# A change to a kernel

A Trainium2 kernel in Tile. Each change is traced through the code before it is run; then its result is given, and at the end why.

## The inputs

From the reference program:

~~~python
D_MODEL = 1024
BATCH = 1
SEQ = 1024
DEPTH = 1
CHUNK = 64
N_MEM = 256
EPS = 1e-6
SB_HEADS = 8
SB_HEAD_DIM = 64
SB_WIDTH = SB_HEADS * SB_HEAD_DIM
SB_Q_BLOCK = 128
GDN_HEADS = 4
GDN_HEAD_DIM = 128
GDN_WIDTH = GDN_HEADS * GDN_HEAD_DIM
CONV_WIDTH = 4
X_HEADS = 4
X_HEAD_DIM = D_MODEL // X_HEADS
PEER_HEADS = 8
PEER_KEYS = 128
PEER_EXPERTS = PEER_KEYS * PEER_KEYS
PEER_TOPK = 16
PEER_QDIM = 256
PEER_TOKEN_BLOCK = 128
IN_SPLIT_SIZES = (SB_WIDTH, SB_WIDTH, SB_WIDTH, GDN_WIDTH, GDN_WIDTH, GDN_WIDTH, GDN_WIDTH,
                  GDN_HEADS, GDN_HEADS, D_MODEL, D_MODEL)
IN_COLS = 3 * SB_WIDTH + 4 * GDN_WIDTH + 2 * GDN_HEADS + 2 * D_MODEL
kernel_name = "hybrid_stickbreak_gdn_peer_block"
_drawn_inputs = setup_inputs
def setup_inputs(seed: int = 0) -> dict:
    key = jax.random.key(seed)
    ks = jax.random.split(key, 24)
    f32 = jnp.float32
    def nrm(k, shape, scale):
        return jax.random.normal(k, shape, f32) * scale
    def gain(k, shape):
        return 1.0 + 0.02 * jax.random.normal(k, shape, f32)
    L, D = DEPTH, D_MODEL
    a_log = jnp.log(jax.random.uniform(ks[5], (L, GDN_HEADS), f32, 1.0, 16.0))
    dt = jnp.exp(jax.random.uniform(ks[6], (L, GDN_HEADS), f32, math.log(1e-3), math.log(1e-1)))
    dt_bias = dt + jnp.log(-jnp.expm1(-dt))
    return {
        "x": nrm(ks[0], (BATCH, SEQ, D), 1.0),
        "mem": nrm(ks[1], (BATCH, N_MEM, D), 1.0),
        "g_mix": gain(ks[2], (L, D)),
        "w_in": nrm(ks[3], (L, D, IN_COLS), D ** -0.5),
        "gdn_conv": nrm(ks[4], (L, CONV_WIDTH, 3 * GDN_WIDTH), CONV_WIDTH ** -0.5),
        "gdn_a_log": a_log,
        "gdn_dt_bias": dt_bias,
        "gdn_norm_g": gain(ks[7], (L, GDN_HEAD_DIM)),
        "w_sb_up": nrm(ks[8], (L, SB_WIDTH, D), SB_WIDTH ** -0.5),
        "w_gdn_up": nrm(ks[9], (L, GDN_WIDTH, D), GDN_WIDTH ** -0.5),
        "w_mix_out": nrm(ks[10], (L, D, D), D ** -0.5),
        "g_cross": gain(ks[11], (L, D)),
        "g_mem": gain(ks[12], (L, D)),
        "w_cq": nrm(ks[13], (L, D, D), D ** -0.5),
        "w_ckv": nrm(ks[14], (L, D, 2 * D), D ** -0.5),
        "w_co": nrm(ks[15], (L, D, D), D ** -0.5),
        "g_peer": gain(ks[16], (L, D)),
        "w_pq": nrm(ks[17], (L, D, PEER_HEADS * PEER_QDIM), D ** -0.5),
        "peer_subkeys": nrm(ks[18], (L, PEER_HEADS, 2, PEER_KEYS, PEER_QDIM // 2), (PEER_QDIM // 2) ** -0.5),
        "peer_u": nrm(ks[19], (L, PEER_EXPERTS, D), D ** -0.5),
        "peer_v": nrm(ks[20], (L, PEER_EXPERTS, D), PEER_HEADS ** -0.5),
        "g_final": gain(ks[21], (D,)),
    }
def setup_inputs(seed=0):
    import zlib
    import numpy as np
    out = dict(_drawn_inputs(seed))
    spreads = {}
    factors = {'gdn_norm_g': 3.811, 'g_cross': 7.562, 'g_mem': 6.01, 'g_final': 7.535, 'g_peer': 8.0}
    for name, (base, spread) in spreads.items():
        noise = np.random.default_rng([zlib.crc32(name.encode()), seed]).standard_normal(out[name].shape)
        drawn = base * np.exp(spread * noise) if base else spread * noise
        out[name] = __import__('jax').numpy.asarray(drawn.astype(out[name].dtype))
    for name, factor in factors.items():
        out[name] = (out[name] * factor).astype(out[name].dtype)
    return out
~~~

## The kernel

This version passes the check below. Parts that the changes do not touch are left out, as marked.

~~~python
from contextlib import ExitStack
from itertools import chain as _chain
import concourse.bass as bass
import concourse.tile as tile
from concourse import mybir
from concourse._compat import with_exitstack
F32 = mybir.dt.float32
F32R = mybir.dt.float32r
BF = mybir.dt.bfloat16
I32 = mybir.dt.int32
U32 = mybir.dt.uint32
U16 = mybir.dt.uint16
AF = mybir.ActivationFunctionType
OP = mybir.AluOpType
AX = mybir.AxisListType
PSUM = bass.MemoryType.PSUM
DRAM = bass.MemoryType.DRAM
P = 128
D = 1024
# ... lines 20 to 26 stand in the diff
NSLOT = 128
NEG = -1e30
C_ID, C_SB, C_DEC, C_TRI, C_NONE, C_MEAN, C_ONE, C_HMEAN, C_CUM, C_PAIR, C_LT = range(11)
NCST = C_LT + 7
O_SB, O_G, O_Z, O_B, O_A, O_GS, O_GG = 0, 1536, 3072, 3584, 3588, 3592, 4616
@with_exitstack
def block_kernel(ctx: ExitStack, tc: tile.TileContext, x_t, mem_t, gains, cst, sel, eye, w_in, conv, a_log,
                 dt_bias, gdn_g, w_sb, w_gdn, w_mix, w_cq, w_ckv, w_co, w_pq, subk, peer_u, peer_v, peer_ut,
                 g_final, out):
    nc = tc.nc
    act, vec, pe, pool, sp = nc.scalar, nc.vector, nc.tensor, nc.gpsimd, nc.sync
    def open_pool(name, bufs=1, space=None, side=None, where=ctx):
        kw = {}
        if space is not None:
            kw["space"] = space
        if side is not None:
            kw["side"] = side
        return where.enter_context(tc.tile_pool(name=name, bufs=bufs, **kw))
    dram = open_pool("dram", space=DRAM)
    const = open_pool("const")
    wp = open_pool("wp", 2)
    gp = open_pool("gp", 1)
    pp = open_pool("pp", 2, PSUM)
    pz = open_pool("pz", 2, PSUM)
    pa = open_pool("pa", 2, PSUM)
    px = open_pool("px", 2, PSUM)
    def copy(o, i, scale=1.0):
        return act.activation(o, i, AF.Copy, scale=scale)
    def func(o, i, f, **kw):
        return act.activation(o, i, f, **kw)
    def stt(o, a, s, b, op0, op1):
        return vec.scalar_tensor_tensor(out=o, in0=a, scalar=s, in1=b, op0=op0, op1=op1)
    def split(hi, lo, src, scale=1.0):
        copy(hi, src, scale)
        if scale == 1.0:
            vec.tensor_sub(lo, src, hi)
        else:
            stt(lo, src, scale, hi, OP.mult, OP.subtract)
    def sigmoid(o, i):
        func(o, i, AF.Exp, scale=-1.0)
        func(o, o, AF.Ln, bias=1.0)
        func(o, o, AF.Exp, scale=-1.0)
    def rsqrt(o, i):
        func(o, i, AF.Ln, bias=epsc)
        func(o, o, AF.Exp, scale=-0.5)
    def acc_keep(o, lhsT, rhs, start):
        pe.matmul(o, lhsT=lhsT, rhs=rhs, start=start, stop=True, skip_group_check=True)
    def z_tile():
        return pz.tile([P, 512], F32, name="z")
    def a_tile():
        return pa.tile([P, 512], F32, name="acc")
    def j_tile():
# ... lines 79 to 84 stand in the diff
            for it in list(its):
                if next(it, run) is run:
                    its.remove(it)
    cs = const.tile([P, NCST, P], F32, name="cs")
    sp.dma_start(cs, cst)
    ident = cs[:, C_ID]
    gn = const.tile([P, 4, KD], F32, name="gn")
    sp.dma_start(gn, gains)
    sl = const.tile([4, 4, P], F32, name="sl")
    sp.dma_start(sl, sel)
    cv = const.tile([P, 12, 4], F32, name="cv")
    sp.dma_start(cv, conv)
    gg = const.tile([P, 1], F32, name="gg")
    sp.dma_start(gg, gdn_g)
    ab = const.tile([4, 2], F32, name="ab")
    sp.dma_start(ab[:, 0:1], a_log)
    sp.dma_start(ab[:, 1:2], dt_bias)
    gf = const.tile([P, 512], F32, name="gf")
# ... lines 103 to 110 stand in the diff
    neg_a = const.tile([4, 1], F32, name="neg_a")
    func(neg_a, ab[:, 0:1], AF.Exp)
    vec.tensor_scalar(neg_a, neg_a, -1.0, None, op0=OP.mult)
    idb = const.tile([P, P], BF, name="idb")
    vec.tensor_copy(idb, ident)
    mk = const.tile([P, 2, P], BF, name="mk")
    vec.tensor_copy(mk, cs[:, C_SB:C_SB + 2])
    trir = const.tile([P, 2, P], F32R, name="trir")
# ... lines 119 to 124 stand in the diff
    vec.memset(tail, 0.0)
    k_sc = dram.tile([P, 4, SEQ], F32, name="k_sc")
    v_sc = dram.tile([P, SEQ // P, 512], F32, name="v_sc")
    mk_sc = dram.tile([P, KD, NMEM], F32, name="mk_sc")
    mv_sc = dram.tile([P, 2, D], F32, name="mv_sc")
    gate_sc = dram.tile([len(GROUPS), 20, P, TMAX], F32, name="gate_sc")
    xn_sc = dram.tile([SEQ, D], F32, name="xn_sc")
    xr_sc = dram.tile([SEQ, D], F32, name="xr_sc")
# ... lines 133 to 149 stand in the diff
        i = 0
        for k in range(kt):
            for a, b in ((wh, hi), (wl, hi), (wh, lo)):
                pe.matmul(ps, lhsT=a[:, k], rhs=b[:, k], start=i == 0, stop=i == 3 * kt - 1)
                i += 1
    def proj(w, col0, ncol, hi, lo, n, kt=KD):
        wv = w.rearrange("(k p) c -> p k c", p=P)
        for c in range(0, ncol, P):
            raw = wp.tile([P, KD, P], F32, name="raw", bufs=3)
            sp.dma_start(raw[:, :kt], wv[:, :, col0 + c:col0 + c + P])
            wh = wp.tile([P, KD, P], F32R, name="wh")
            wl = wp.tile([P, KD, P], F32R, name="wl")
            split(wh[:, :kt], wl[:, :kt], raw[:, :kt])
            ps = j_tile()[:, :n]
            mm3(ps, wh, wl, hi, lo, kt)
            yield c // P, ps
    def memory_kv():
        with ExitStack() as es:
            mp = open_pool("mp", 1, where=es)
            tmp = open_pool("mt", 2, where=es)
            mt = mp.tile([P, KD, NMEM], F32, name="mt")
            sp.dma_start(mt, mem_t.rearrange("(k p) m -> p k m", p=P))
            hi, lo = mp.tile([P, KD, NMEM], F32R, name="mhi"), mp.tile([P, KD, NMEM], F32R, name="mlo")
            norm_t(hi, lo, tmp, lambda k: mt[:, k], 2, NMEM)
            mv = mp.tile([P, 2, D], F32, name="mt")
            for i, ps in proj(w_ckv, 0, 2 * D, hi, lo, NMEM):
                e = tmp.tile([P, NMEM], F32, name="me")
                copy(e, ps)
                if i < KD:
                    sp.dma_start(mk_sc[:, i], e)
                else:
                    pt = z_tile()
                    for b in range(2):
                        pe.transpose(pt[:, b * P:(b + 1) * P], e[:, b * P:(b + 1) * P], ident)
                    vec.tensor_copy(mv[:, :, (i - KD) * P:(i - KD + 1) * P],
                                    pt[:, :2 * P].rearrange("p (b c) -> p b c", b=2))
            sp.dma_start(mv_sc, mv)
    xt_v = x_t.rearrange("(k p) t -> p k t", p=P)
    def stick(tmp, kT, vN, qT, sbo, e, qb, t0, on_act):
        r = slice(64 * e, 64 * e + 64)
        qs = slice(qb * P - t0, (qb + 1) * P - t0)
        car, oT_ = a_tile(), a_tile()
        for kb in range(qb, -1, -1):
            ks = slice(kb * P, (kb + 1) * P)
            z = z_tile()
# ... lines 195 to 199 left out
            func(l, z, AF.Abs)
            func(l, l, AF.Exp, scale=-1.0)
            func(l, l, AF.Ln, bias=1.0)
            stt(l, z, 0.0, l, OP.max, OP.add)
            sh = tmp.tile([P, 512], F32R, name="sh")
            so = tmp.tile([P, 512], F32R, name="so")
            split(sh, so, l)
# ... lines 207 to 209 left out
            if kb == qb:
                func(a, z, AF.Exp)
            else:
                (copy if on_act else vec.tensor_copy)(a, car)
                vec.tensor_add(a, z, a)
                func(a, a, AF.Exp)
            if kb:
                for s in (sh, so):
                    acc_keep(car, trir[:, 1], s, kb == qb and s is sh)
# ... lines 219 to 221 left out
        copy(sbo[r, :, qs], by4(oT_[r]))
    class Chunk:
        def __init__(self, tmp, par, qc, kc, vc, bT, gT):
            self.tmp, self.par = tmp, par
            self.qc, self.kc, self.vc, self.bT, self.gT = qc, kc, vc, bT, gT
        def t4(self, name, own=False, bufs=1):
            return self.tmp.tile([P, 4, P], F32, name=f"{name}{self.par}" if own else name, bufs=bufs)
        def ps(self):
            return by4(a_tile() if self.par else z_tile())
        def prepare(self):
            tmp, bT, gT, kc, qc = self.tmp, self.bT, self.gT, self.kc, self.qc
# ... lines 233 to 279 left out
        def level(self, l):
            b = self.t4("B", True, 2)
            pool.tensor_tensor(b, self.AT, (cs[:, C_LT + l, None, :]).to_broadcast([P, 4, P]), op=OP.mult)
            return b
        def inverse(self):
            yield from self.prepare()
            XT = self.t4("XT", True)
            vec.tensor_add(XT, self.level(0), ident[:, None, :].to_broadcast([P, 4, P]))
            nb = self.level(1)
            ps = self.ps()
            for h in range(4):
                pe.transpose(ps[:, h], XT[:, h], ident)
            X = self.t4("X", True)
            copy(X, ps)
            for l in range(1, 7):
# ... lines 295 to 301 left out
                copy(J, ps)
                yield
# ... lines 304 to 306 left out
                if l < 6:
# ... lines 308 to 311 left out
                    copy(X, ps)
                XT = self.t4("XT", True)
                (copy if l % 2 else vec.tensor_copy)(XT, pT)
                yield
            self.XT = XT
        def scan(self, S, S2, o):
            XT, sc, bg = self.XT, self.sc, self.bg
            ps = self.ps()
            for h in range(4):
                pe.transpose(ps[:, h], self.vc[:, h], ident)
# ... lines 322 to 324 left out
            for h in range(4):
                pe.transpose(ps[:, h], self.kc[:, h], ident)
# ... lines 327 to 329 left out
            yield
# ... lines 331 to 334 left out
            copy(nw, ps, -1.0)
            yield
# ... lines 337 to 341 left out
            copy(vn, ps)
            yield
# ... lines 344 to 346 left out
            for h in range(4):
                stt(S2[:, h], S[:, h], sc[:, 2, h:h + 1], ps[:, h], OP.mult, OP.add)
# ... lines 349 to 352 left out
            copy(o, ps)
            yield
    chunk_no = [0]
    def token_mixing(g, t0, T, x1_where):
        NB = T // P
        t1 = t0 + T
        last = t1 == SEQ
        with ExitStack() as eo:
            po = open_pool(f"po{g}", 1, where=eo)
            xh, xl = po.tile([P, KD, T], F32R, name="xhi"), po.tile([P, KD, T], F32R, name="xlo")
            sbo = po.tile([P, 4, T], F32, name="sbo")
# ... lines 364 to 375 stand in the diff
                    sp.dma_start(kT[:, :, :t0], k_sc[:, :, :t0])
                    sp.dma_start(vN[:, :t0 // P], v_sc[:, :t0 // P])
                qT = pn.tile([P, 4, T], F32, name="qT")
                for i, ps in proj(w_in, O_SB, 1536, xh, xl, T):
                    if i < 4:
                        copy(qT[:, i], ps, 0.125)
                    elif i < 8:
                        copy(kT[:, i - 4, t0:t1], ps)
                    else:
                        e = po.tile([P, T], F32, name="ev", bufs=2)
                        copy(e, ps)
                        pt = z_tile()
                        for b in range(NB):
                            pe.transpose(pt[:, b * P:(b + 1) * P], e[:, b * P:(b + 1) * P], ident)
                        copy(vN[:, t0 // P:t1 // P, (i - 8) * P:(i - 7) * P],
                             pt[:, :T].rearrange("p (b c) -> p b c", c=P))
                if not last:
                    sp.dma_start(k_sc[:, :, t0:t1], kT[:, :, t0:t1])
                    sp.dma_start(v_sc[:, t0 // P:t1 // P], vN[:, t0 // P:t1 // P])
# ... lines 395 to 428 stand in the diff
                for i in range(12):
                    d = qkv[i // 4][:, i % 4]
                    h = tmp.tile([P, T], F32, name="h")
                    sigmoid(h, d)
                    vec.tensor_mul(d, d, h)
                for i in range(8):
                    d = qkv[i // 4][:, i % 4]
                    h = tmp.tile([P, T], F32, name="h")
                    func(h, d, AF.Square)
                    ps = a_tile()[:, :T]
                    pe.matmul(ps, lhsT=cs[:, C_ONE], rhs=h, start=True, stop=True)
                    h = tmp.tile([P, T], F32, name="h")
                    rsqrt(h, ps)
                    stt(d, d, P ** -0.5 if i < 4 else 1.0, h, OP.mult, OP.mult)
                chunks, scans = [], []
                for c in range(NB):
                    cc = slice(c * P, (c + 1) * P)
                    ch = Chunk(tmp, c % 2, qkv[0][:, :, cc], qkv[1][:, :, cc], qkv[2][:, :, cc], bT[:, cc], gT[:, cc])
# ... lines 447 to 450 left out
                run(*[ch.inverse() for ch in chunks[:2]])
                run(chunks[0].scan(*scans[0]))
                run(chunks[1].scan(*scans[1]), *[ch.inverse() for ch in chunks[2:]])
                if NB > 2:
                    run(chunks[2].scan(*scans[2]))
                n = 0
                for o, m in ((O_Z, 512), (O_GS, 2048)):
                    for i, ps in proj(w_in, o, m, xh, xl, T):
                        e = po.tile([P, T], F32, name="ev", bufs=2)
                        sigmoid(e, ps)
# ... lines 461 to 466 left out
            x1 = open_pool(f"x1{g}", 1, side="right", where=x1_where).tile([P, KD, T], F32, name="x1")
            with ExitStack() as es:
                p1 = open_pool(f"e1{g}", 1, where=es)
                tmp = open_pool(f"e2{g}", 2, where=es)
                sbh = po.tile([P, 4, T], F32R, name="gc0")
                sbl = po.tile([P, 4, T], F32R, name="gc1")
                for i in range(4):
                    split(sbh[:, i], sbl[:, i], sbo[:, i])
                oh = po.tile([P, 4, T], F32R, name="gc2")
                ol = p1.tile([P, 4, T], F32R, name="ol")
                for h in range(4):
# ... lines 478 to 483 left out
                    stt(oT[:, h], oT[:, h], gg, q, OP.mult, OP.mult)
# ... lines 485 to 487 left out
                    split(oh[:, h], ol[:, h], q)
                mh = po.tile([P, KD, T], F32R, name="xhi")
                ml = po.tile([P, KD, T], F32R, name="xlo")
                ws, wg = proj(w_sb, 0, D, sbh, sbl, T, 4), proj(w_gdn, 0, D, oh, ol, T, 4)
                for i in range(KD):
                    m = []
                    for b, it in enumerate((ws, wg)):
                        _, ps = next(it)
# ... lines 496 to 500 left out
                    split(mh[:, i], ml[:, i], m[0])
                for i, ps in proj(w_mix, 0, D, mh, ml, T):
                    xr = tmp.tile([P, T], F32, name="zr")
                    sp.dma_start(xr, xt_v[:, i, t0:t1])
                    vec.tensor_add(x1[:, i], ps, xr)
        return x1
    def cross(g, x1, T):
        NB = T // P
        with ExitStack() as es:
            p1 = open_pool(f"c1{g}", 1, where=es)
            tmp = open_pool(f"c2{g}", 2, where=es)
            mK = p1.tile([P, KD, NMEM], F32, name="mK")
            sp.dma_start(mK, mk_sc)
            mV = p1.tile([P, 2, D], F32, name="mV")
            sp.dma_start(mV, mv_sc)
            hi, lo = p1.tile([P, KD, T], F32R, name="xhi"), p1.tile([P, KD, T], F32R, name="xlo")
            norm_t(hi, lo, tmp, lambda k: x1[:, k], 1, T)
            qT = p1.tile([P, KD, T], F32, name="qT")
            for i, ps in proj(w_cq, 0, D, hi, lo, T):
                copy(qT[:, i], ps, 1.0 / 16)
            oh, ol = p1.tile([P, KD, T], F32R, name="xhi"), p1.tile([P, KD, T], F32R, name="xlo")
            for h in range(4):
                pT = tmp.tile([P, 2, T], F32, name="pT")
                for b in range(NB):
                    bs = slice(b * P, (b + 1) * P)
                    s = z_tile()[:, :NMEM]
# ... lines 527 to 529 left out
                    vec.tensor_reduce(mx[:, 0:1], s, op=OP.max, axis=AX.X)
                    vec.tensor_scalar(mx[:, 0:1], mx[:, 0:1], -1.0, None, op0=OP.mult)
                    p = tmp.tile([P, NMEM], F32, name="p")
                    func(p, s, AF.Exp, bias=mx[:, 0:1], accum_out=mx[:, 1:2])
                    vec.reciprocal(mx[:, 1:2], mx[:, 1:2])
                    vec.tensor_scalar(p, p, mx[:, 1:2], None, op0=OP.mult)
                    tp = a_tile().rearrange("p (m t) -> p m t", m=4)[:, :2]
                    for m in range(2):
                        pe.transpose(tp[:, m], p[:, m * P:(m + 1) * P], ident)
                    copy(pT[:, :, bs], tp)
                for d in range(2):
                    ps = j_tile()[:, :T]
                    for m in range(2):
                        pe.matmul(ps, lhsT=mV[:, m, (2 * h + d) * P:(2 * h + d + 1) * P], rhs=pT[:, m],
                                  start=m == 0, stop=m == 1)
# ... lines 545 to 566 stand in the diff
                s = a_tile()[:, :T].rearrange("p (b n) -> p b n", n=P)
                for b in range(NB):
                    pe.matmul(s[:, b], lhsT=q[:, b * P:(b + 1) * P], rhs=sk[:, i], start=True, stop=True)
                s0 = tmp.tile([P, NB, P], F32, name="s0")
                copy(s0, s)
                s1 = tmp.tile([P, NB, P], F32, name="s1")
                for b in range(NB):
                    vec.max(tv[:, b, i, 0:8], s0[:, b])
                for b in range(NB):
                    vec.match_replace(s1[:, b], tv[:, b, i, 0:8], s0[:, b], -3.0e38)
                for b in range(NB):
                    vec.max_index(ti[:, b, i, 0:8], tv[:, b, i, 0:8], s0[:, b])
                for b in range(NB):
# ... lines 580 to 594 stand in the diff
                for b in range(NB):
                    e = acc[:, b] if dense else tmp.tile([P, D], F32, name="tr", bufs=1)
                    for hh in range(2):
                        tp = z_tile()
                        for k in range(4):
                            pe.transpose(tp[:, k * P:(k + 1) * P], src[:, 4 * hh + k, b * P:(b + 1) * P], ident)
# ... lines 601 to 618 stand in the diff
            vec.max(bs[:, h, 0:8], cd[:, h])
        for h in range(8):
            vec.match_replace(ce[:, h], bs[:, h, 0:8], cd[:, h], -3.0e38)
        for h in range(8):
            vec.max_index(bp[:, h, 0:8], bs[:, h, 0:8], cd[:, h])
        for h in range(8):
            vec.max(bs[:, h, 8:16], ce[:, h])
        for h in range(8):
            vec.max_index(bp[:, h, 8:16], bs[:, h, 8:16], ce[:, h])
        gt = tmp.tile([P, 8, 16], F32, name="gt")
        vec.tensor_sub(gt, bs, bs[:, :, 0:1].to_broadcast([P, 8, 16]))
        func(gt, gt, AF.Exp)
        sm = tmp.tile([P, 8], F32, name="sm")
        vec.tensor_reduce(sm, gt, op=OP.add, axis=AX.X)
        vec.reciprocal(sm, sm)
        vec.tensor_mul(gt, gt, sm[:, :, None].to_broadcast([P, 8, 16]))
# ... lines 635 to 638 left out
        vec.tensor_single_scalar(ra[:, 0], pi, 4, op=OP.arith_shift_right)
        vec.tensor_single_scalar(ra[:, 1], pi, 2, op=OP.arith_shift_right)
        vec.tensor_single_scalar(rb[:, 0], pi, 15, op=OP.bitwise_and)
        vec.tensor_single_scalar(rb[:, 1], pi, 3, op=OP.bitwise_and)
        fa = tmp.tile([P, 2, 8, 16], BF, name="fa")
        fb = tmp.tile([P, 2, 8, 16], BF, name="fb")
        vec.tensor_copy(fa, ra)
        vec.tensor_copy(fb, rb)
        vec.tensor_scalar(fa[:, 1], fa[:, 1], -12.0, None, op0=OP.add)
        lm = tmp.tile([P, 8, 16], U16, name="lm")
        vec.tensor_single_scalar(lm, pi, 64, op=OP.is_ge)
        vec.copy_predicated(fa[:, 0], lm, fa[:, 1])
        vec.copy_predicated(fb[:, 0], lm, fb[:, 1])
        ex = tmp.tile([P, 2, 8, 16], F32, name="ex")
        for w, f in enumerate((fa, fb)):
            one = tmp.tile([P, 8, 16, 16], BF, name="one")
            vec.tensor_tensor(one, f[:, 0, :, :, None].to_broadcast([P, 8, 16, 16]),
                              io16[:, None, None, :].to_broadcast([P, 8, 16, 16]), op=OP.is_equal)
            vec.tensor_mul(one, one, pick(iff, w)[:, :, None, :].to_broadcast([P, 8, 16, 16]))
            vec.tensor_reduce(ex[:, w], one, op=OP.add, axis=AX.X)
        return gt, ex
    def store_choice(tmp, gt, ex, blk):
        rows = slice(blk * P, (blk + 1) * P)
        sp.dma_start(gt_sc[rows], gt.rearrange("p h a -> p (h a)"))
        ef = tmp.tile([P, NSLOT], F32, name="ef")
        stt(ef.rearrange("p (h a) -> p h a", h=8), ex[:, 0], 128.0, ex[:, 1], OP.mult, OP.add)
        eid = tmp.tile([P, 2, NSLOT], I32, name="eid")
        vec.tensor_copy(eid[:, 0], ef)
        sp.dma_start(id_sc[rows], eid[:, 0])
        tp = z_tile()
        pe.transpose(tp[:, :P], ef, ident)
        vec.tensor_copy(eid[:, 1], tp[:, :P])
        sp.dma_start(it_sc[blk], eid[:, 1])
    def fetch(src, index):
        t = gp.tile([P, D], F32, name="row", bufs=5)
        pool.indirect_dma_start(out=t, out_offset=None, in_=src,
                                in_offset=bass.IndirectOffsetOnAxis(ap=index, axis=0))
        return t
    def retrieve_u(blk, keep):
        rows = slice(blk * P, (blk + 1) * P)
        ix = gp.tile([P, NSLOT], I32, name="ix", bufs=2)
        sp.dma_start(ix, id_sc[rows])
        gt = gp.tile([P, NSLOT], F32, name="ggt", bufs=2)
        sp.dma_start(gt, gt_sc[rows])
# ... lines 683 to 692 stand in the diff
        tc.keep_in_program_order(act.preload_act_table_set("natural_log_exp_and_others"))
        vec.tensor_mul(hh, hh, gt)
        tp = px.tile([P, 512], F32, name="ac")
        pe.transpose(tp[:, :P], hh, ident)
        ht = gp.tile([P, P], F32, name="ht", bufs=2)
        copy(ht, tp[:, :P])
        keep.append(ht)
    def retrieve_v(blk, keep):
        ht = keep[0]
        it = gp.tile([P, P], I32, name="it", bufs=2)
        sp.dma_start(it, it_sc[blk])
        for q in range(2):
            ac = px.tile([P, 512], F32, name="ac")
            for w in range(2):
                c0 = 64 * q + 32 * w
                sb = gp.tile([P, 32, 32], F32, name="sb")
                vec.tensor_mul(sb, ey, ht[:, c0:c0 + 32, None].to_broadcast([P, 32, 32]))
                for j in range(32):
                    t = fetch(peer_v, it[:, c0 + j:c0 + j + 1])
# ... lines 712 to 714 left out
                    yield
            r0 = blk * P + 64 * q
            xr = gp.tile([P, 512], F32, name="xr")
            y = gp.tile([P, 512], F32, name="y")
            for d in range(2):
                sp.dma_start(xr[64 * d:64 * d + 64], xr_sc[r0:r0 + 64, 512 * d:512 * d + 512])
            vec.tensor_add(y, ac, xr)
            finish(y, xr, ac, r0)
    def finish(y, scr, ps, r0):
        fs = gp.tile([P, 2], F32, name="fs", bufs=2)
        func(scr, y, AF.Square, accum_out=fs[:, 0:1])
        pe.matmul(ps[:, 0:1], lhsT=cs[:, C_PAIR], rhs=fs[:, 0:1], start=True, stop=True)
        rsqrt(fs[:, 1:2], ps[:, 0:1])
# ... lines 728 to 781 stand in the diff
                        ps = z_tile()
                        i, bs, dd = 0, slice(b * P, (b + 1) * P), slice(512 * d, 512 * d + 512)
                        for ah, al, vh, vl in part:
                            for a, v in ((ah, vh), (al, vh), (ah, vl)):
                                pe.matmul(ps, lhsT=a[:, bs], rhs=v[:, dd], start=i == 0, stop=i == 3 * RG - 1)
                                i += 1
# ... lines 788 to 794 stand in the diff
                func(scr, acc[:, b], AF.Square, scale=D ** -0.5, accum_out=fs[:, 0:1])
                rsqrt(fs[:, 1:2], fs[:, 0:1])
                o = gp.tile([P, D], F32, name="row", bufs=5)
                stt(o, acc[:, b], fs[:, 1:2], gfull, OP.mult, OP.mult)
                sp.dma_start(out[t0 + b * P:t0 + (b + 1) * P], o)
    def retrieve(t0, T):
        pending = None
        for blk in range(t0 // P, (t0 + T) // P):
            keep = []
            its = [retrieve_u(blk, keep)]
            if pending:
                its.append(retrieve_v(*pending))
            run(*its)
            pending = (blk, keep)
# ... lines 809 to 828 stand in the diff
    m = np.zeros((NCST, P, P), np.float32)
    m[C_ID] = r == c
    m[C_SB] = np.where(r >= c, NEG, 0.0)
    m[C_DEC] = np.where(c >= r, 0.0, NEG)
    m[C_TRI] = np.where(r >= c, -1.0, 0.0)
    m[C_NONE] = -1.0
    m[C_MEAN] = 1.0 / D
    m[C_ONE] = 1.0
    m[C_HMEAN] = 1.0 / P
    m[C_CUM] = r <= c
    m[C_PAIR] = np.where(r % 64 == c % 64, 1.0 / D, 0.0)
# ... lines 840 to 845 left out
    return np.ascontiguousarray(m.transpose(1, 0, 2)), sel, np.eye(32, dtype=np.float32).reshape(1, 32 * 32)
def _arrays(inputs):
    import numpy as np
    a = {n: np.asarray(v) for n, v in inputs.items()}
    cst, sel, eye = _constants(np)
    fold = lambda v: v.reshape(KD, P).T
    lay = dict(
        x_t=a["x"][0].T, mem_t=a["mem"][0].T,
        gains=np.stack([fold(a[n][0]) for n in ("g_mix", "g_cross", "g_mem", "g_peer")], axis=1),
        cst=cst, sel=sel, eye=eye, w_in=a["w_in"][0],
# ... lines 856 to 861 left out
        peer_u=a["peer_u"][0], peer_v=a["peer_v"][0], peer_ut=a["peer_u"][0].T, g_final=a["g_final"])
    return {n: np.ascontiguousarray(v) for n, v in lay.items()}
def kernel(**inputs):
# ... lines 865 to 872 left out
    args["out"] = nc.dram_tensor("out_0_dram", (SEQ, D), F32, kind="ExternalOutput").ap()
# ... lines 874 to 876 left out
    return r.results[0]["out_0_dram"].reshape(1, SEQ, D)
~~~

## The check

Each version is built for the chip and then run in the instruction-level simulator with its race detector on. The run must end, and the outputs must be finite and agree with the reference within bounds. A version can fail by a data race, a semaphore race, a deadlock, NaN or inf, wrong values, a read of memory that it has not written, or a refusal by the build. The simulator fills memory that was never written with NaN and refuses most reads of bytes that still belong to an earlier tile. Tile gives a tile its slot at its first write; tiles of one tag take their slots in the order in which the code first writes them, while other ready work may be reordered; a deadlock over slots is found when the kernel is built.

## Change 1, to the kernel above

~~~diff
--- before.py
+++ after.py
@@ -20,7 +20,7 @@
 SEQ = 1024
 NMEM = 256
 GROUPS = ((0, 256), (256, 384), (640, 384))
-NDENSE = 1
+NST = 1
 TMAX = max(n for _, n in GROUPS)
 KD = D // P
 EPS = 1e-6
@@ -79,6 +79,11 @@
         return pp.tile([P, 512], F32, name="pj")
     def by4(t):
         return t.rearrange("p (h t) -> p h t", h=4)
+    def mix(a, b):
+        done = False
+        while not done:
+            done = next(a, run) is run
+            done = (next(b, run) is run) and done
     def run(*its):
         its = list(its)
         while its:
@@ -103,8 +108,12 @@
     for h in range(2):
         sp.dma_start(gf[64 * h:64 * h + 64], bass.AP(tensor=g_final.tensor, offset=g_final.offset + 512 * h,
                                                      ap=[[0, 64], [1, 512]]))
-    ey = const.tile([P, 32, 32], F32, name="ey")
-    sp.dma_start(ey.rearrange("p a b -> p (a b)"), bass.AP(tensor=eye.tensor, offset=eye.offset, ap=[[0, P], [1, 1024]]))
+    ey = const.tile([P, 32, 32], BF, name="ey")
+    with tc.tile_pool(name="eyp", bufs=1) as eyp:
+        e32 = eyp.tile([P, 32, 32], F32, name="e32")
+        sp.dma_start(e32.rearrange("p a b -> p (a b)"),
+                     bass.AP(tensor=eye.tensor, offset=eye.offset, ap=[[0, P], [1, 1024]]))
+        vec.tensor_copy(ey, e32)
     epsc = const.tile([P, 1], F32, name="epsc")
     vec.memset(epsc, EPS)
     act.preload_act_table_set("natural_log_exp_and_others")
@@ -119,6 +128,8 @@
     vec.tensor_copy(trir, cs[:, C_TRI:C_TRI + 2])
     io16 = const.tile([P, 16], BF, name="io16")
     pool.iota(io16, pattern=[[1, 16]], base=0, channel_multiplier=0, allow_small_or_imprecise_dtypes=True)
+    io128 = const.tile([P, P], F32, name="io128")
+    pool.iota(io128, pattern=[[1, P]], base=0, channel_multiplier=0, allow_small_or_imprecise_dtypes=True)
     state = [const.tile([P, 4, P], F32, name=f"state{i}") for i in range(2)]
     vec.memset(state[0], 0.0)
     tail = const.tile([P, 12, 3], F32, name="tail")
@@ -133,17 +144,18 @@
     id_sc = dram.tile([SEQ, NSLOT], I32, name="id_sc")
     it_sc = dram.tile([SEQ // P, NSLOT, P], I32, name="it_sc")
     gt_sc = dram.tile([SEQ, NSLOT], F32, name="gt_sc")
-    g_sc = dram.tile([P, P, TMAX], F32, name="g_sc")
+    g_sc = dram.tile([GROUPS[-1][1] // 32, P, P, 32], F32, name="g_sc")
+    h_sc = dram.tile([P, P, GROUPS[-1][1]], F32, name="h_sc")
     def norm_t(hi, lo, tmp, xs, gi, n, keep=None):
         ps = a_tile()[:, :n]
         for k in range(KD):
-            sq = tmp.tile([P, n], F32, name="sq")
+            sq = tmp.tile([P, n], F32, name="sq", bufs=2)
             func(sq, xs(k), AF.Square)
             pe.matmul(ps, lhsT=cs[:, C_MEAN], rhs=sq, start=k == 0, stop=k == KD - 1)
         rs = tmp.tile([P, n], F32, name="rs", bufs=1)
         rsqrt(rs, ps)
         for k in range(KD):
-            y = tmp.tile([P, n], F32, name="sq") if keep is None else keep[:, k]
+            y = tmp.tile([P, n], F32, name="sq", bufs=2) if keep is None else keep[:, k]
             stt(y, xs(k), gn[:, gi, k:k + 1], rs, OP.mult, OP.mult)
             split(hi[:, k], lo[:, k], y)
     def mm3(ps, wh, wl, hi, lo, kt):
@@ -364,12 +376,40 @@
             qkv = [po.tile([P, 4, T], F32, name=f"gc{i}") for i in range(3)]
             bT = po.tile([4, T], F32, name="bT")
             gT = po.tile([4, T], F32, name="gT")
+            for k in range(0, KD, 2):
+                sp.dma_start(qkv[k // 4][:, k % 4:k % 4 + 2], xt_v[:, k:k + 2, t0:t1])
+            norm_t(xh, xl, po, lambda k: qkv[k // 4][:, k % 4], 0, T)
+            for i, ps in proj(w_in, O_G, 1536, xh, xl, T):
+                c = po.tile([P, T + 3], F32, name="ev", bufs=2)
+                copy(c[:, 3:], ps)
+                vec.tensor_copy(c[:, :3], tail[:, i])
+                vec.tensor_copy(tail[:, i], c[:, T:])
+                d = qkv[i // 4][:, i % 4]
+                copy(d, c[:, 0:T], cv[:, i, 0:1])
+                for j in range(1, 4):
+                    stt(d, c[:, j:j + T], cv[:, i, j:j + 1], d, OP.mult, OP.add)
+            raw = wp.tile([P, KD, P], F32, name="raw", bufs=3)
+            vec.memset(raw, 0.0)
+            wv = w_in.rearrange("(k p) c -> p k c", p=P)
+            sp.dma_start(raw[:, :, 0:4], wv[:, :, O_B:O_B + 4])
+            sp.dma_start(raw[:, :, 32:36], wv[:, :, O_A:O_A + 4])
+            wh = wp.tile([P, KD, P], F32R, name="wh")
+            wl = wp.tile([P, KD, P], F32R, name="wl")
+            split(wh, wl, raw)
+            ps = j_tile()[:, :T]
+            mm3(ps, wh, wl, xh, xl, KD)
+            sigmoid(bT, ps[0:4])
+            ya = po.tile([4, T], F32, name="sq", bufs=2)
+            yb = po.tile([4, T], F32, name="rs")
+            func(ya, ps[32:36], AF.Identity, bias=ab[:, 1:2])
+            func(yb, ya, AF.Abs)
+            func(yb, yb, AF.Exp, scale=-1.0)
+            func(yb, yb, AF.Ln, bias=1.0)
+            stt(yb, ya, 0.0, yb, OP.max, OP.add)
+            vec.tensor_scalar(gT, yb, neg_a, None, op0=OP.mult)
             with ExitStack() as es:
                 pn = open_pool(f"pn{g}", 1, where=es)
                 tmp = open_pool(f"ta{g}", 2, where=es)
-                for k in range(0, KD, 2):
-                    sp.dma_start(qkv[k // 4][:, k % 4:k % 4 + 2], xt_v[:, k:k + 2, t0:t1])
-                norm_t(xh, xl, tmp, lambda k: qkv[k // 4][:, k % 4], 0, T)
                 kT = pn.tile([P, 4, t1], F32, name="kT")
                 vN = pn.tile([P, t1 // P, 512], F32, name="vN")
                 if g:
@@ -395,34 +435,6 @@
                 for qb in range(t0 // P, t1 // P):
                     for e in range(2):
                         stick(tmp, kT, vN, qT, sbo, e, qb, t0, g > 0)
-                for i, ps in proj(w_in, O_G, 1536, xh, xl, T):
-                    c = po.tile([P, T + 3], F32, name="ev", bufs=2)
-                    copy(c[:, 3:], ps)
-                    vec.tensor_copy(c[:, :3], tail[:, i])
-                    vec.tensor_copy(tail[:, i], c[:, T:])
-                    d = qkv[i // 4][:, i % 4]
-                    copy(d, c[:, 0:T], cv[:, i, 0:1])
-                    for j in range(1, 4):
-                        stt(d, c[:, j:j + T], cv[:, i, j:j + 1], d, OP.mult, OP.add)
-                raw = wp.tile([P, KD, P], F32, name="raw", bufs=3)
-                vec.memset(raw, 0.0)
-                wv = w_in.rearrange("(k p) c -> p k c", p=P)
-                sp.dma_start(raw[:, :, 0:4], wv[:, :, O_B:O_B + 4])
-                sp.dma_start(raw[:, :, 32:36], wv[:, :, O_A:O_A + 4])
-                wh = wp.tile([P, KD, P], F32R, name="wh")
-                wl = wp.tile([P, KD, P], F32R, name="wl")
-                split(wh, wl, raw)
-                ps = j_tile()[:, :T]
-                mm3(ps, wh, wl, xh, xl, KD)
-                sigmoid(bT, ps[0:4])
-                ya = tmp.tile([4, T], F32, name="sq")
-                yb = tmp.tile([4, T], F32, name="rs", bufs=1)
-                func(ya, ps[32:36], AF.Identity, bias=ab[:, 1:2])
-                func(yb, ya, AF.Abs)
-                func(yb, yb, AF.Exp, scale=-1.0)
-                func(yb, yb, AF.Ln, bias=1.0)
-                stt(yb, ya, 0.0, yb, OP.max, OP.add)
-                vec.tensor_scalar(gT, yb, neg_a, None, op0=OP.mult)
             oT = open_pool(f"pq{g}", 1, where=eo).tile([P, 4, T], F32, name="oT")
             with ExitStack() as es:
                 tmp = open_pool(f"d2{g}", 2, where=es)
@@ -545,22 +557,24 @@
                     split(oh[:, 2 * h + d], ol[:, 2 * h + d], ps)
             for i, ps in proj(w_co, 0, D, oh, ol, T):
                 vec.tensor_add(x1[:, i], ps, x1[:, i])
-    def routing(g, x1, t0, T, dense=None):
+    def routing(g, x1, t0, T, where, dense=None):
         NB = T // P
+        p2 = open_pool(f"r3{g}", 1, side="right", where=where)
+        tv = p2.tile([P, NB, 16, 16], F32, name="tv")
+        ti = p2.tile([P, NB, 16, 16], U32, name="ti")
+        if dense:
+            hi, lo, acc, _ = dense
+            xn = None
+        else:
+            xn = p2.tile([P, KD, T], F32, name="xn")
         with ExitStack() as es:
             p1 = open_pool(f"r1{g}", 1, where=es)
             tmp = open_pool(f"r2{g}", 2, where=es)
             sk = p1.tile([P, 16, P], F32, name="sk")
             sp.dma_start(sk, subk)
-            if dense:
-                xn = None
-                hi, lo, acc, sel3 = dense
-            else:
-                xn = p1.tile([P, KD, T], F32, name="xn")
+            if not dense:
                 hi, lo = p1.tile([P, KD, T], F32R, name="xhi"), p1.tile([P, KD, T], F32R, name="xlo")
             norm_t(hi, lo, tmp, lambda k: x1[:, k], 3, T, keep=xn)
-            tv = p1.tile([P, NB, 16, 16], F32, name="tv")
-            ti = p1.tile([P, NB, 16, 16], U32, name="ti")
             for i, ps in proj(w_pq, 0, 2048, hi, lo, T):
                 q = tmp.tile([P, T], F32, name="q")
                 copy(q, ps)
@@ -580,15 +594,6 @@
                     vec.max(tv[:, b, i, 8:16], s1[:, b])
                 for b in range(NB):
                     vec.max_index(ti[:, b, i, 8:16], tv[:, b, i, 8:16], s1[:, b])
-            for b in range(NB):
-                gt, ex = choose(tmp, tv[:, b], ti[:, b])
-                if dense:
-                    for w, src in enumerate((ex[:, 0], ex[:, 1], gt)):
-                        tp = z_tile()
-                        pe.transpose(tp[:, :P], src.rearrange("p h a -> p (h a)"), ident)
-                        copy(sel3[:, w, b * P:(b + 1) * P], tp[:, :P])
-                else:
-                    store_choice(tmp, gt, ex, t0 // P + b)
             for src, dst in ((xn, xn_sc), (x1, xr_sc)):
                 if src is None:
                     continue
@@ -601,18 +606,19 @@
                         copy(e[:, hh * 512:(hh + 1) * 512], tp)
                     if not dense:
                         sp.dma_start(dst[t0 + b * P:t0 + (b + 1) * P], e)
+        return p2, tv, ti
     def choose(tmp, tv, ti):
         pick = lambda t, w: t.rearrange("p (h s) a -> p h s a", s=2)[:, :, w]
         v0, v1 = pick(tv, 0), pick(tv, 1)
         iff = tmp.tile([P, 16, 16], BF, name="iff")
         vec.tensor_copy(iff, ti)
-        cd = tmp.tile([P, 8, 112], F32, name="cd", bufs=1)
+        cd = tmp.tile([P, 8, 112], F32, name="cd")
         vec.tensor_add(cd[:, :, :64].rearrange("p h (a b) -> p h a b", b=16),
                        v0[:, :, 0:4, None].to_broadcast([P, 8, 4, 16]), v1[:, :, None, :].to_broadcast([P, 8, 4, 16]))
         vec.tensor_add(cd[:, :, 64:].rearrange("p h (a b) -> p h a b", b=4),
                        v0[:, :, 4:16, None].to_broadcast([P, 8, 12, 4]),
                        v1[:, :, None, 0:4].to_broadcast([P, 8, 12, 4]))
-        ce = tmp.tile([P, 8, 112], F32, name="ce", bufs=1)
+        ce = tmp.tile([P, 8, 112], F32, name="ce")
         bs = tmp.tile([P, 8, 16], F32, name="bs")
         bp = tmp.tile([P, 8, 16], U32, name="bp")
         for h in range(8):
@@ -683,10 +689,9 @@
         xs = gp.tile([P, D], F32, name="xs")
         sp.dma_start(xs, xn_sc[rows])
         hh = gp.tile([P, NSLOT], F32, name="hh", bufs=2)
-        scr = gp.tile([P, D], BF, name="scr")
         for j in range(NSLOT):
             t = fetch(peer_u, ix[:, j:j + 1])
-            vec.tensor_tensor_reduce(out=scr, in0=t, in1=xs, scale=1.0, scalar=0.0, op0=OP.mult, op1=OP.add,
+            vec.tensor_tensor_reduce(out=t, in0=t, in1=xs, scale=1.0, scalar=0.0, op0=OP.mult, op1=OP.add,
                                      accum_out=hh[:, j:j + 1])
             yield
         func(hh, hh, AF.Gelu)
@@ -728,54 +733,67 @@
         stt(y, y, fs[:, 1:2], gf, OP.mult, OP.mult)
         for d in range(2):
             sp.dma_start(out[r0:r0 + 64, 512 * d:512 * d + 512], y[64 * d:64 * d + 64])
-    def spread_gates(g, sel3, T):
-        with ExitStack() as es:
-            tmp = open_pool(f"g{g}", 2, where=es)
-            io = tmp.tile([P, P], F32, name="io", bufs=1)
-            pool.iota(io, pattern=[[1, P]], base=0, channel_multiplier=0, allow_small_or_imprecise_dtypes=True)
-            for c0 in range(0, T, 64):
-                st = tmp.tile([P, P, 64], F32, name="st")
-                for c in range(c0, c0 + 64, 4):
+    def pick_gates(g, p2, tv, ti, sel3, T):
+        for b in range(T // P):
+            gt, ex = choose(p2, tv[:, b], ti[:, b])
+            for w, src in enumerate((ex[:, 0], ex[:, 1], gt)):
+                tp = z_tile()
+                pe.transpose(tp[:, :P], src.rearrange("p h a -> p (h a)"), ident)
+                copy(sel3[:, w, b * P:(b + 1) * P], tp[:, :P])
+            yield
+            for c0 in range(b * P, b * P + P, 32):
+                st = p2.tile([P, P, 32], F32, name="st", bufs=NST)
+                for c in range(c0, c0 + 32, 4):
                     ps = by4(a_tile())
                     for j in range(4):
-                        o0 = tmp.tile([P, P], F32, name="o0", bufs=4)
-                        o1 = tmp.tile([P, P], F32, name="o1", bufs=4)
+                        o0 = p2.tile([P, P], F32, name="o0", bufs=4)
+                        o1 = p2.tile([P, P], F32, name="o1", bufs=4)
                         t = c + j
-                        vec.tensor_scalar(o0, io, sel3[:, 0, t:t + 1], sel3[:, 2, t:t + 1], op0=OP.is_equal, op1=OP.mult)
-                        vec.tensor_scalar(o1, io, sel3[:, 1, t:t + 1], None, op0=OP.is_equal)
+                        vec.tensor_scalar(o0, io128, sel3[:, 0, t:t + 1], sel3[:, 2, t:t + 1], op0=OP.is_equal, op1=OP.mult)
+                        pool.tensor_scalar(o1, io128, sel3[:, 1, t:t + 1], None, op0=OP.is_equal)
                         pe.matmul(ps[:, j], lhsT=o1, rhs=o0, start=True, stop=True)
                     copy(st[:, :, c - c0:c - c0 + 4], ps.rearrange("p j r -> p r j"))
-                for r in range(0, P, 32):
-                    sp.dma_start(g_sc[r:r + 32, :, c0:c0 + 64].rearrange("r p t -> p r t"), st[:, r:r + 32])
-    def retrieve_dense(g, xh, xl, acc, t0, T):
+                    yield
+                sp.dma_start(g_sc[c0 // 32], st)
+    RG = 4
+    def dense_h(xh, xl, T, where):
+        tmp = open_pool("dh", 2, where=where)
+        ut_v = peer_ut.rearrange("(k p) e -> p k e", p=P)
+        for r0 in range(0, P, RG):
+            h = tmp.tile([P, RG, T], F32, name="h")
+            for j in range(RG):
+                r = r0 + j
+                raw = wp.tile([P, KD, P], F32, name="raw", bufs=3)
+                sp.dma_start(raw, ut_v[:, :, r * P:(r + 1) * P])
+                uh = wp.tile([P, KD, P], F32R, name="wh")
+                ul = wp.tile([P, KD, P], F32R, name="wl")
+                split(uh, ul, raw)
+                ps = j_tile()[:, :T]
+                mm3(ps, uh, ul, xh, xl, KD)
+                func(h[:, j], ps, AF.Gelu)
+                yield
+            sp.dma_start(h_sc[:, r0:r0 + RG, :T], h)
+    def dense_v(acc, t0, T):
         NB = T // P
-        RG = 4
         with ExitStack() as es:
-            tmp = open_pool(f"h{g}", 2, where=es)
-            ut_v = peer_ut.rearrange("(k p) e -> p k e", p=P)
+            tmp = open_pool("dv", 2, where=es)
             for r0 in range(0, P, RG):
+                gm = tmp.tile([P, T // 32, RG, 32], F32, name="gm")
+                sp.dma_start(gm, g_sc[:, :, r0:r0 + RG].rearrange("c p r t -> p c r t"))
+                h = tmp.tile([P, RG, T], F32, name="h")
+                sp.dma_start(h, h_sc[:, r0:r0 + RG, :T])
                 part = []
-                for r in range(r0, r0 + RG):
-                    raw = wp.tile([P, KD, P], F32, name="raw", bufs=3)
-                    sp.dma_start(raw, ut_v[:, :, r * P:(r + 1) * P])
-                    uh = wp.tile([P, KD, P], F32R, name="wh")
-                    ul = wp.tile([P, KD, P], F32R, name="wl")
-                    split(uh, ul, raw)
-                    vr = tmp.tile([P, D], F32, name="vr")
+                for j in range(RG):
+                    r = r0 + j
+                    vr = tmp.tile([P, D], F32, name="vr", bufs=3)
                     sp.dma_start(vr, peer_v[r * P:(r + 1) * P])
                     vh = tmp.tile([P, D], F32R, name="vh", bufs=RG + 1)
                     vl = tmp.tile([P, D], F32R, name="vl", bufs=RG + 1)
                     split(vh, vl, vr)
-                    gm = tmp.tile([P, T], F32, name="gm")
-                    sp.dma_start(gm, g_sc[r, :, :T])
-                    ps = j_tile()[:, :T]
-                    mm3(ps, uh, ul, xh, xl, KD)
-                    h = tmp.tile([P, T], F32, name="h")
-                    func(h, ps, AF.Gelu)
-                    vec.tensor_mul(h, h, gm)
+                    vec.tensor_mul(h[:, j].rearrange("p (c t) -> p c t", t=32), h[:, j].rearrange("p (c t) -> p c t", t=32), gm[:, :, j])
                     ah = tmp.tile([P, T], F32R, name="ah", bufs=RG + 1)
                     al = tmp.tile([P, T], F32R, name="al", bufs=RG + 1)
-                    split(ah, al, h)
+                    split(ah, al, h[:, j])
                     part.append((ah, al, vh, vl))
                 for b in range(NB):
                     for d in range(2):
@@ -788,7 +806,6 @@
                         vec.tensor_add(acc[:, b, dd], ps, acc[:, b, dd])
             gfull = gp.tile([P, D], F32, name="row", bufs=5)
             sp.dma_start(gfull, bass.AP(tensor=g_final.tensor, offset=g_final.offset, ap=[[0, P], [1, D]]))
-            act.preload_act_table_set("natural_log_exp_and_others")
             for b in range(NB):
                 fs = tmp.tile([P, 2], F32, name="fs")
                 scr = gp.tile([P, D], F32, name="row", bufs=5)
@@ -809,20 +826,26 @@
         run(retrieve_v(*pending))
     for g, (t0, T) in enumerate(GROUPS):
         with ExitStack() as ed:
+            dense = None
             with ExitStack() as ex:
                 x1 = token_mixing(g, t0, T, ex)
                 cross(g, x1, T)
-                dense = None
-                if g >= len(GROUPS) - NDENSE:
+                if g == len(GROUPS) - 1:
                     pd = open_pool(f"pd{g}", 1, where=ed)
                     dense = (pd.tile([P, KD, T], F32R, name="xh"), pd.tile([P, KD, T], F32R, name="xl"),
                              pd.tile([P, T // P, D], F32, name="acc"), pd.tile([P, 3, T], F32, name="sel3"))
-                routing(g, x1, t0, T, dense)
+                pool_c, tv, ti = routing(g, x1, t0, T, ex, dense)
+                if dense:
+                    with ExitStack() as eh:
+                        a, b = pick_gates(g, pool_c, tv, ti, dense[3], T), dense_h(*dense[:2], T, eh)
+                        mix(a, b)
+                else:
+                    for b in range(T // P):
+                        store_choice(pool_c, *choose(pool_c, tv[:, b], ti[:, b]), t0 // P + b)
             if g:
                 retrieve(*GROUPS[g - 1])
             if dense:
-                spread_gates(g, dense[3], T)
-                retrieve_dense(g, *dense[:3], t0, T)
+                dense_v(dense[2], t0, T)
 def _constants(np):
     i = np.arange(P)
     r, c = i[:, None], i[None, :]
~~~

### Trace

1. The hunks, in order.
- `NDENSE` becomes `NST = 1`, the slot count of tag `st`.
- `mix(a, b)` alternates two generators.
- `ey` becomes BF, copied from `e32` in the short-lived pool `eyp`; new constant `io128` from `pool.iota`.
- `g_sc` becomes [12, 128, 128, 32]; new `h_sc` [128, 128, 384]; tag `sq` gets `bufs=2`.
- The x load, `norm_t`, the O_G projection and the `bT`/`gT` block move ahead of `pn`/`ta` and use `po` tags `sq`, `rs`, `ev`.
- `routing` opens right-side pool `r3` (bufs 1) for `tv`, `ti`, `xn`; `choose` moves to the caller; `cd`, `ce` lose `bufs=1`.
- `scr` goes; the reduce writes `t` in place.
- `spread_gates` becomes `pick_gates` (`st` [128,128,32], `o1` on `pool`); `retrieve_dense` splits into `dense_h` and `dense_v`; one table preload goes.
- The main loop runs `mix` inside `ex`, for g = 2.

2. `mix`: an exhausted generator makes `next` return `run` on every later call, so the loop ends once both are spent. For T = 384 `pick_gates` yields 3 × (1 + 4 × 8) = 99 times and `dense_h` 128 times. The store after the last `yield` of each runs on the following `next`, so `g_sc[11]` and `h_sc[:, 124:128]` are written.

3. Moved mixing block. Does `qkv` lose x before the norm reads it? `norm_t(xh, xl, po, lambda k: qkv[k // 4][:, k % 4], 0, T)` reads `gc0` and `gc1` in both loops; `copy(d, c[:, 0:T], cv[:, i, 0:1])` overwrites them after a matmul that needs all of `xh`, itself split from those reads. `c` is filled by `copy(c[:, 3:], ps)` and `vec.tensor_copy(c[:, :3], tail[:, i])`, all T + 3 columns. `ya` takes tag `sq` with `bufs=2`, as in `norm_t`. `yb` takes `rs`, one slot, whose last reader is the k = 7 `stt` of `norm_t`, which does not depend on `yb`; the slot frees.

4. `ey`: `e32` is loaded whole (1024 columns) and copied before `eyp` closes. Zeros and ones are exact in bf16, and `vec.tensor_mul(sb, ey, ...)` is a VectorE op writing F32 `sb`.

5. `choose` in a one-slot pool. Tag `one` is taken twice per call: the w = 0 tile is last read by `vec.tensor_reduce(ex[:, w], one, ...)`, issued before the w = 1 write. `gt` and `ex` of block b are read by the three transposes (dense) or by `store_choice` before block b + 1 writes them. Lines 635 to 638 are left out, so their tiles are not traced. No printed tile is wanted twice at once.

6. `g_sc` layout. `pe.matmul(ps[:, j], lhsT=o1, rhs=o0, ...)` gives partition = second index p, column = first index r. The copy puts it at `st[p, r, t]`, and `sp.dma_start(g_sc[c0 // 32], st)` stores chunk c0/32: c0 = 0 gives 0, 160 gives 5, 352 gives 11 of 12. The load `g_sc[:, :, r0:r0 + RG].rearrange("c p r t -> p c r t")` fills `gm` [128, 12, 4, 32], and `gm[:, :, j]` matches `h[:, j]` viewed as [128, 12, 32], token c·32 + t. In `dense_h`, partition p of `ps` is expert r·128 + p, the same pairing. Each `ps` gets four `start=True, stop=True` matmuls on disjoint columns with nothing accumulated, so cleared bits lose no data.

7. Is `pool.tensor_scalar(o1, io128, sel3[:, 1, t:t + 1], None, op0=OP.is_equal)` legal? All three operands are in SBUF (`r3`, `const`, `pd`), so GpSimd's lack of PSUM access is not touched, and each partition reads only its own row. `sel3` block b is written by the three `copy` calls before the first `yield` of that block. Whether GpSimd takes `is_equal` with a pointer scalar, the Trainium skill does not say; this stays open.

8. PSUM under `mix`: `z` for transposes, `acc` for gates, `pj` for `mm3`. Each tile is drained by a `copy` or `func` within its own step, so the interleave holds no bank across a `yield`.

9. Space at g = 2 during `mix`, per partition. `ex` is still open, so `x1` and `r3` stay live; `r1`, `r2` are closed.
- `const`: `cs` 18 × 512 = 9216, `gf` 2048, `ey` 2048, `sl` 2048, states 4096, `trir` 1024, `mk` 512, `io128` 512, `idb` 256, small tiles about 700: 22.5 KB.
- `wp`: `raw` 3 × 4096, `wh` and `wl` 2 × 4096 each: 28672.
- `gp`: `row` 20480, `xs` 4096, `sb` 4096, `xr` and `y` 4096, five 512-byte tags twice 5120: about 37900.
- `x1` 12288.
- `pd`: 12288 × 3 + 4608 = 41472.
- `r3`: `tv`, `ti` 6144; `cd`, `ce` 7168; `one` 4096; `st` 16384; `o0`, `o1` 4096; other printed tiles about 4900, unseen ones a little more: about 45000.
- `dh`: 2 × 6144 = 12288.
Total about 200100 bytes, 195.5 KiB, against about 208 KiB usable by the Trainium skill's page SBUF — State Buffer. It fits with roughly 12 KiB spare.

10. Other space peaks. `dense_v`: fixed 89100 + `pd` 41472 + `gm` 12288, `h` 12288, `vr` 12288, `vh`/`vl` 40960, `ah`/`al` 15360 = 223750 bytes, 218.5 KiB? The sum is redone in bytes: 12288 × 3 = 36864; + 40960 = 77824; + 15360 = 93184; + `fs`. 89100 + 41472 + 93184 = 223756.

11. That is above about 208 KiB, so the same sum is tested on the passing code: `vr` 8192, `vh`/`vl` 40960, `gm` 3072, `h` 3072, `ah`/`al` 15360 = 70656; fixed part larger by `ey` 2048 and `scr` 2048, less `io128` 512: 92700; with `pd`, 204800 bytes, which fits. The new version adds 22528 in `dv` and saves 3584: 223750.

12. The fixed part is checked. NCST = C_LT + 7 = 17, so `cs` is 8704, not 9216; the total falls to about 223240. `dense_v` takes `gp` tag `row` and leaves `wp` unused, but `wp`, `gp` and `const` are opened on `ctx` and last the whole kernel; `pd` is on `ed`, live for `acc`, and keeps `xh`, `xl`, `sel3` in it. `x1`, `r3` and `dh` are closed and were not counted. The excess is about 10 KiB; counting only the large tags (`wp` 28672, `row`/`xs`/`sb`/`xr`/`y` 32768, `cs`/`ey`/`gf`/states 16896, `pd` 41472, `dv` 93184) already gives 212992, about the whole budget, with `sl`, `trir` and ten smaller tags still to place.

13. Remaining: the in-place `tensor_tensor_reduce(out=t, in0=t, ...)` overlaps exactly, and `t` is not read again. With the preload removed, the Trainium skill's page ScalarE: Activation LUTs states that the back end puts a load before each activation that needs one. `h_sc` is read only after all 32 groups are stored.

14. Weighing. Indices, tags and writers close in steps 2 to 8. Pool `dv` must coexist with `const`, `wp`, `gp` and `pd`, about 218 KiB against about 208 KiB, independent of schedule and met at build time, ahead of any run. The GpSimd compare, if refused, is also a build refusal. The forecast is that the build refuses the kernel for SBUF space.

Verdict before the run: the build refuses it (chance of passing: 12 in 100).

### Result

The version was refused by the build.

~~~text
ValueError: Not enough space for pool "dv" with 91.0625 kb per partition, max_allocated=0 in MemoryType.SB. There was 80.90625 kb per partition left
  Pool allocated at kernel.py:44
  line 898, in kernel: block_kernel(tc, **args)
~~~

## Trying a fix

Steps 10 to 12 found it: `dv` asks for 91.0625 kb, their 93184 bytes plus `fs`, and 80.90625 kb is left, 10.15625 too few. `pd` still holds `xh` and `xl`, 24 kb that only `routing` and `dense_h` use; they need a pool that closes with `ex`.

~~~diff
--- before.py
+++ after.py
@@ -833,5 +833,6 @@
                 if g == len(GROUPS) - 1:
                     pd = open_pool(f"pd{g}", 1, where=ed)
-                    dense = (pd.tile([P, KD, T], F32R, name="xh"), pd.tile([P, KD, T], F32R, name="xl"),
+                    ph = open_pool(f"ph{g}", 1, where=ex)
+                    dense = (ph.tile([P, KD, T], F32R, name="xh"), ph.tile([P, KD, T], F32R, name="xl"),
                              pd.tile([P, T // P, D], F32, name="acc"), pd.tile([P, 3, T], F32, name="sel3"))
                 pool_c, tv, ti = routing(g, x1, t0, T, ex, dense)
~~~

Closing `ph` with `ex` returns 24 kb, so about 104.9 kb stands before `dv` against 91.0625. It opens after `pd` and closes before it, and `dh` closes earlier still, so the left stack unwinds in order. No earlier peak grows, and the last reader of both tiles is `mm3` in `dense_h`. What remains is a fault that the refusal hid, above all the GpSimd compare or the long interleave, so passing is likely but not sure. Chance of passing: 83 in 100.

The patched version passed the check.

The run confirms that `dv` fits once `xh` and `xl` close with `ex`, and that the build accepts the GpSimd compare doubted in step 7; the patched version was not run on a chip. The patch cures the fault for the check and gives up no part of the change. By count, `bufs=RG` for `vh`, `vl`, `ah` and `al` would free 11264 bytes, more than the missing 10400, at the cost of the spare slots.

## Why change 1 failed

Every SBUF pool open at one moment must fit in a partition together, each tag counted as size times slots; the refusal of the build gives this rule. A pool also keeps the bytes of its tags until it closes, even after the last reader of their tiles.

Before the change, `gm` and `h` were [P, T] and `vr` had two slots, so a pool of about 70656 bytes fitted beside the same `pd`, whose `xh` and `xl` the same loop still read.

On a chip. The build refuses this version, so no program exists and nothing reaches a chip.

The trace in hindsight. Step 10 decided it: the 93184 bytes of `dv` beside a live `pd`. The excess of about 10 KiB in step 12 was right.

Step 9, "`cs` 18 × 512 = 9216": NCST is 17, so it is 8704; step 12 corrected it.

Step 12, "with `sl`, `trir` and ten smaller tags still to place", is an undercount: the printed code has eighteen, eleven in `const`, six in `gp` and `fs` in `dv`.

Step 9, "other printed tiles about 4900": `iff`, `bs`, `bp`, `gt`, `sm`, `fa`, `fb`, `lm` and `ex` come to 4384 bytes. The `r3` total of step 9 rested partly on left-out lines, as did step 5. The patched version keeps `pool.tensor_scalar(o1, ...)`, `choose` in a one-slot pool and the interleave of `mix`; it passed, so the space during `mix` fits, though no run tested each of these alone.

To carry over. When a fused loop is split into phases and its tiles grow by a group factor, sum each new SBUF pool (size × bufs per tag) against every SBUF pool still open, and check whether an outer pool keeps tiles whose last reader has moved to an earlier phase.
